# A change to a kernel

A Trainium2 kernel in raw Bass. Each change is traced through the code before it is run; then its result is given, and at the end why.

## The inputs

From the reference program:

~~~python
D_MODEL = 2048
BATCH = 1
SEQ = 256
DEPTH = 1
HEAD_DIM = 64
HEADS_PER_MIXER = 8
N_MIXERS = 4
MIX_WIDTH = N_MIXERS * HEADS_PER_MIXER * HEAD_DIM
D_FF = 4 * D_MODEL
QBLK = 128
EPS = 1e-6
NEG = -1e30
BIG = 1e30
N_BUCKETS = 32
MAX_EXACT = 16
MAX_DISTANCE = 4096
N_BIAS_HEADS = 3 * HEADS_PER_MIXER
NSA_KV_GROUPS = 2
NSA_Q_PER_GROUP = HEADS_PER_MIXER // NSA_KV_GROUPS
NSA_KV_WIDTH = NSA_KV_GROUPS * HEAD_DIM
NSA_CMP_LEN = 32
NSA_CMP_STRIDE = 16
NSA_CMP_HIDDEN = 256
NSA_SEL_LEN = 64
NSA_TOP_N = 16
NSA_WINDOW = 512
MOBA_BLOCK = 256
MOBA_TOPK = 3
LONGNET_PATTERNS = ((128, 1), (512, 4), (2048, 16))
GW = HEADS_PER_MIXER * HEAD_DIM
PROJ_SIZES = (
    GW, NSA_KV_WIDTH, NSA_KV_WIDTH, NSA_KV_WIDTH, NSA_KV_WIDTH, NSA_KV_WIDTH, NSA_KV_WIDTH, 3 * HEADS_PER_MIXER,
    GW, GW, GW,
    GW, GW, GW, HEADS_PER_MIXER,
    GW, GW, GW,
)
PROJ_WIDTH = 5920
GRID_W = 64
CTX_LEN = 256
HG_WIDTH = 1024
HY_WIDTH = D_MODEL - HG_WIDTH
HG_HEAD_DIM = 128
CHUNK = 64
def setup_inputs(seed=0):
    out = dict(first_inputs(seed))
    for name, value in second_inputs(seed + 1).items():
        if name != "x":
            out[name + "_2"] = value
    return out
def setup_inputs(seed=0):
    import zlib
    import numpy as np
    out = dict(_drawn_inputs(seed))
    spreads = {}
    factors = {'ctx_2': 8.0,
     'c_ctx_2': 8.0,
     'hgrn_lb_logits_2': 2.819,
     'hgrn_norm_g_2': 8.0,
     'hy_conv_b_2': 4.951,
     'flt_freq_2': 4.749,
     'norm2_g_2': 4.312}
    for name, (base, spread) in spreads.items():
        noise = np.random.default_rng([zlib.crc32(name.encode()), seed]).standard_normal(out[name].shape)
        drawn = base * np.exp(spread * noise) if base else spread * noise
        out[name] = __import__('jax').numpy.asarray(drawn.astype(out[name].dtype))
    for name, factor in factors.items():
        out[name] = (out[name] * factor).astype(out[name].dtype)
    return out
~~~

## The kernel

This version passes the check below. Parts that the changes do not touch are left out, as marked.

~~~python
import math
from contextlib import ExitStack
import numpy as np
import concourse.bass as bass
from concourse import mybir
from concourse.alu_op_type import AluOpType as ALU
F32 = mybir.dt.float32
F32R = mybir.dt.float32r
U32 = mybir.dt.uint32
ACT = mybir.ActivationFunctionType
AX = mybir.AxisListType
P = 128
T = 256
D = 2048
# ... lines 15 to 18 left out
EPS = 1e-6
# ... lines 20 to 43 left out
B_WIN, B_WOUT, B_MLP1, B_CTX, B_HY, B_HG, B_G, B_WOUT2, B_MLP2 = 0, 12, 16, 48, 56, 62, 70, 72, 76
N_BLOCKS = 109
B_LAST = 107
UPB = 8
# ... lines 48 to 56 left out
def block_chunks(b):
    return len(CHUNKS[b]) if b < B_WOUT else 3 if B_CTX <= b < B_HY else 2 if b >= B_LAST else 4
# ... lines 59 to 61 left out
F_SPEC = (16, 17, 24, 25)
F_ROOT = 28
C_SQUARE, C_ROOT = (5, 6, 9, 10), 11
# ... lines 65 to 72 stand in the diff
HY_DFT = (40, 42, 44, 46)
HY_CONV = (50, 51, 52, 53)
G2_ROWS = (4, 5, 6, 7)
# ... lines 76 to 101 left out
    add = np.where(d >= 0, 0.0, NEG) * np.ones((24, 1))
# ... lines 103 to 126 left out
def count(b, g, per, c=0):
    n = b * per + c
    return n if g is None else g * (GB * per) + n
def program(nc, a, out_n):
    ctx = ExitStack()
    with ctx:
        sems = {}
        def S(name):
            if name not in sems:
                sems[name] = ctx.enter_context(nc.semaphore(name))
            return sems[name]
# ... lines 138 to 146 left out
        X = at("x_res", 80 * K, [P, 2, D])
# ... lines 148 to 151 left out
        IDN = at("ident", o, [P, P])
        ONE = at("ones", o + 512, [P, T])
        STD = at("std", o + 1536, [P, T])
        RSTD = at("rstd", o + 2560, [P, T])
        GROW = at("gain_row", o + 1536, [P, 512])
        SIL = at("silu_c", o + 3584, [P, KC, 2])
        TINY = at("tiny", o + 3712, [P, 96])
# ... lines 159 to 161 left out
        LB = at("hg_lb", o + 5088, [P, 2, 8])
        SSP = at("ss_parts", o + 5152, [P, 8, 2, 4])
# ... lines 164 to 169 stand in the diff
        EX = at("att_e", A0 + 59 * K, [P, 2, 2, 384])
        PTS = at("att_pT", 64 * K, [P, 2, 384])
# ... lines 172 to 187 left out
        Y = at("y", A0, [P, 2, D])
# ... lines 189 to 249 left out
        G = [nc.alloc_psum_tensor(f"p_gemm{i}", [P, 2, 512], F32).ap() for i in range(2)]
        PBS = nc.alloc_psum_tensor("p_b", [P, 4, 512], F32).ap()
        PB = [PBS[:, i, :] for i in range(4)]
# ... lines 253 to 258 left out
        def cols512(t, m):
            return t[:, :, 512 * m:512 * m + 512]
# ... lines 261 to 269 left out
        WIN_SLOTS = UPB * B_WOUT
        START = [24] + [27 + 3 * u for u in range(1, NU)]
        unit_at = {s: u for u, s in enumerate(START)}
        SLOTS = START[-1] + D_PV + 1
# ... lines 274 to 300 left out
        OUT_SLOT, OUT_EARLY, MIX_FIRST = WIN_SLOTS, SLOTS - WIN_SLOTS, 84
# ... lines 302 to 312 left out
        def _(sp):
            def rows(w, k0, col, n):
                return w[bass.ds(k0, 4 * P), bass.ds(col, n)].rearrange("(k p) n -> p k n", p=P)
            def weight_tile(b, j, src):
                if b > 0:
                    sp.wait_ge(S("lo_ready"), count(b - 1, None, UPB, 2 * j + 2))
                sp.dma_start(RAW[:, j, :, 0:src.shape[-1]], src).then_inc(S(f"w_loaded{j}"), 16)
                ada_after(b, j)
            def ada_tile(n, q):
# ... lines 322 to 325 left out
                if n == 0 and q == 1:
                    sp.wait_ge(S("unit_used"), count(B_MLP1 - 1, None, UPB, 2))
                if n == ADA_STEP[B_HY - 1] and q == 0:
                    sp.wait_ge(S("tok_lo"), TURN0[5] + 8)
                if n > 0:
                    if q == 1 and n % 2 == 0:
                        sp.wait_ge(S("ada_used"), n // 2)
                    else:
                        sp.wait_ge(S("ada_summed"), count(n, None, UPB, 4 * q - 3))
# ... lines 335 to 354 left out
            sp.dma_start(IDN[:, :], a["ident"]).then_inc(S("ident_loaded"), 16)
            for b in range(B_WOUT):
                for j in range(4):
                    src = rows(a["w_in"], j * 4 * P, P * CH_AT[b], P * block_chunks(b))
                    if b == 0:
                        sp.dma_start(cols512(X, j), cols512(x_tok, j)).then_inc(S(f"x_loaded{j}"), 16)
# ... lines 361 to 381 left out
        def _(pool):
            n_own = [0]
            def own(ins):
                n_own[0] += 1
                ins.then_inc(S("pool_own"), 1)
                pool.wait_ge(S("pool_own"), n_own[0])
# ... lines 388 to 437 left out
            def gain_row(row, m):
# ... lines 439 to 441 left out
                elif row == 0 or m == 0:
                    pool.wait_ge(S("mix_gained"), 8 * row + 2 * m)
# ... lines 444 to 462 left out
            def ctx_piece(i):
# ... lines 464 to 468 left out
                else:
                    pool.wait_ge(S("tok_lo"), TURN0[3] + 2 * (i - 6) + 2)
                pool.dma_start(CX[i % 2][:, :, :], cols512(ctx_tok, i % 4)).then_inc(S(f"ctx_loaded{i % 2}"), 16)
# ... lines 472 to 518 left out
            pool.dma_start(GFB[:, :], a["gains"][2:3, :].to_broadcast([P, D])).then_inc(S("final_rows_loaded"), 16)
# ... lines 520 to 529 left out
        def _(act):
            n_own = [0]
            def own(ins):
                n_own[0] += 1
                ins.then_inc(S("act_own"), 1)
                act.wait_ge(S("act_own"), n_own[0])
            def hi(b, g, s):
                n = P * (block_chunks(b) if g is None else 4)
                if b == 0 and s == 0:
                    act.wait_ge(S("w_first"), 16)
                else:
                    act.wait_ge(S(f"w_loaded{s // 2}"), count(b + 1, g, 16))
                if g is not None or b > 0 or s >= 4:
                    act.wait_ge(S("unit_used"), count(b, g, UPB, s - 3))
                act.activation(WH[:, s % 4, :, 0:n], RAW[:, s // 2, 2 * (s % 2):2 * (s % 2) + 2, 0:n], ACT.Copy)\
                   .then_inc(S("hi_ready"), 1)
# ... lines 546 to 550 left out
            def squares(n, tb, col, src, junk):
                act.activation(junk, src, ACT.Square, accum_out=SSP[:, n, tb, col:col + 1]).then_inc(S("ctx_sq" if n == 3 else "sq"), 1)
            def root(n):
                act.wait_ge(S("ss"), n + 1)
                act.activation(RST[:, n, :], SSS[:, n, :], ACT.Sqrt, bias=prm("eps"), scale=1.0 / D).then_inc(S("std"), 1)
            def root_table():
                act.activation(TINY[:, 60:61], prm("eps"), ACT.Sqrt)
            def round_gain(n, j, gain):
                act.wait_ge(S("turned"), TURN0[n] + j + 1)
                for cc in range(2):
                    ins = act.activation(HH[:, 2 * j + cc, :], PB[j % 3][:, T * cc:T * cc + T], ACT.Identity,
                                         scale=prm(gain, 2 * j + cc))
                ins.then_inc(S("tok_hi"), 1)
            def round_mod(n, j, bank, u32, dst, gain, shift, col):
                act.wait_ge(S("turned"), TURN0[n] + j + 1)
                for cc in range(2):
                    c = 2 * j + cc
                    ins = act.activation(u32[:, cc, :], PB[bank][:, T * cc:T * cc + T], ACT.Identity,
                                         bias=MOD[:, shift + c, col:col + 1], scale=GSC[:, gain, c:c + 1])
                own(ins)
                act.activation(dst[:, 2 * j:2 * j + 2, :], u32, ACT.Copy).then_inc(S("tok_hi"), 1)
            act.wait_ge(S("prm_loaded"), 16)
            act.activation(TINY[:, 64:96], prm("c", 0, 32), ACT.Exp, scale=-1.0).then_inc(S("exp_c"), 1)
            round_gain(0, 0, "g_mix_pre")
            hi(0, None, 0)
            for s in range(1, 3):
                round_gain(0, s, "g_mix_pre")
                hi(0, None, s)
            hi(0, None, 3)
            def x0_squares(half):
                for piece in range(2 * half, 2 * half + 2):
                    act.wait_ge(S(f"x_loaded{piece}"), 16)
# ... lines 583 to 588 stand in the diff
                act.wait_ge(S("max_ready"), u + 1)
                for g in range(2):
                    act.activation(e[:, g, 0:n0], e[:, g, 0:n0], ACT.Exp, bias=top[:, g:g + 1], accum_out=total[:, g:g + 1])
# ... lines 592 to 594 left out
            def probs_out(u):
# ... lines 596 to 599 left out
                if PAIRS[u][0] == "cmp":
                    own(act.activation(PTS[0:NCMP0, :, 0:P], ps[0:NCMP0, :, 0:P], ACT.Copy))
                    act.activation(PTS[0:NCMP, :, P:T], ps[0:NCMP, :, P:T], ACT.Copy).then_inc(S("pT_out"), 1)
                else:
                    act.activation(PTS[:, :, :], ps[:, :, 0:384], ACT.Copy).then_inc(S("pT_out"), 1)
            def values_out(b):
                act.wait_ge(S("unit_used"), count(b + 1, None, UPB))
                act.wait_ge(S("rstd"), 1)
# ... lines 608 to 611 left out
            def mixed_top(m):
                if m == 1:
                    act.wait_ge(S("unit_used"), count(B_WOUT, None, UPB))
                act.wait_ge(S("att_out"), MIX_DONE[m])
                act.activation(O0H[:, :, :] if m == 0 else mix_part(HH, m), mix_src(m), ACT.Copy).then_inc(S("wo_hi"), 1)
            for s in range(SLOTS):
                if s == S_GELU:
                    act.wait_ge(S("gelu_arg"), 1)
                    act.activation(GT[:, 2, :], GT[:, 1, :], ACT.Exp, scale=-1.0).then_inc(S("gelu_exp"), 1)
# ... lines 621 to 626 left out
                if s == S_MISC + 2:
                    act.wait_ge(S("misc_nat"), 1)
                    act.activation(MISC[:, :, 0:24], MISC[:, :, 0:24], ACT.Exp, scale=-1.0).then_inc(S("gate_exp"), 1)
# ... lines 630 to 632 left out
                if s < WIN_SLOTS:
# ... lines 634 to 640 left out
                        if b in V_BLOCKS:
                            values_out(b)
                    if s in (5, 6):
# ... lines 644 to 649 stand in the diff
                        mixed_top(2)
                    slot(B_WOUT, None, s - OUT_SLOT)
                u = unit_at.get(s)
# ... lines 653 to 655 left out
            def window(n):
# ... lines 657 to 659 left out
                act.wait_ge(S("flt_loaded"), 16 * 3)
                act.activation(WIN[:, dc, :], DELTA[:, 512 * hf:512 * hf + 512], ACT.Exp, scale=prm("tneg", dc))\
                   .then_inc(S("flt_win"), 1)
# ... lines 663 to 669 stand in the diff
                        act.wait_ge(S("flt_arg"), n + 1)
                        act.activation(FA[:, :], FA[:, :], ACT.Sin).then_inc(S("flt_sin"), 1)
                    if r in F_WIN:
                        window(F_WIN.index(r))
                    if r in F_SPEC:
# ... lines 675 to 677 left out
                        own(act.activation(KR[:, f, 512 * hf:512 * hf + 512], PB[0][:, :], ACT.Copy))
                        act.activation(KI[:, f, 512 * hf:512 * hf + 512], PB[1][:, :], ACT.Copy).then_inc(S("flt_k_out"), 1)
# ... lines 680 to 698 stand in the diff
            def relu(b0, acts0, q):
                act.wait_ge(S("unit_used"), count(b0 + q + 1, None, UPB))
                act.wait_ge(S("act_lo"), acts0 + q)
                act.activation(R2[:, :, :], gview(q % 2), ACT.Relu).then_inc(gemm_read(q)[0], 1)
            def down_copy(b, m):
                act.wait_ge(S("unit_used"), count(b + 1, None, UPB))
                act.activation(cols512(Y, m), G[b % 2][:, :, :], ACT.Copy).then_inc(gemm_read(b)[0], 1)
            def sum_squares(n, m, src, ready, n_ready):
                act.wait_ge(S(ready), n_ready)
                for tb in range(2):
                    act.wait_ge(S("sq"), SQ0[n] + 2 * m + tb)
                    squares(n, tb, m, cols512(src, m)[:, tb, :], PB[2][:, :])
            def ctx_squares(i):
                act.wait_ge(S(f"ctx_loaded{i % 2}"), 16 * (i // 2 + 1))
                for tb in range(2):
                    squares(3, tb, i, CX[i % 2][:, tb, :], CX[i % 2][:, tb, :])
# ... lines 715 to 721 left out
            for g in range(GROUPS):
                b0, acts0 = B_MLP1 + GB * g, 4 * g
                for q in range(GB):
                    for s in range(UPB):
# ... lines 726 to 731 stand in the diff
                            relu(b0, acts0, q)
                        if g == GROUPS - 1 and q >= 4:
# ... lines 734 to 738 left out
                            if r == C_ROOT:
                                root(3)
# ... lines 741 to 743 left out
                            if q > 4 and s == 0:
                                sum_squares(4, q - 5, Y, f"gemm_read{(q - 1) % 2}", gemm_read(b0 + q - 1)[1])
# ... lines 746 to 753 left out
            def ctx_start(h):
                b = B_CTX + h
                act.wait_ge(S("unit_used"), count(b + 1, None, UPB))
# ... lines 757 to 762 left out
                act.activation(HVT[:, :, :], gview(b % 2)[:, 2:3, :], ACT.Copy).then_inc(gemm_read(b)[0], 1)
# ... lines 764 to 801 left out
            def middle_taps(i):
                b = B_HY + i
                act.wait_ge(S("unit_used"), count(b + 1, None, UPB))
                if i == 0:
                    act.wait_ge(S("unit_used"), count(B_HY, None, UPB))
# ... lines 807 to 816 left out
            def lat_start(h):
                b = B_HG + h
                act.wait_ge(S("unit_used"), count(b + 1, None, UPB))
# ... lines 820 to 830 left out
                act.activation(dst(HQ[:, :, :]), src(3), ACT.Copy).then_inc(gemm_read(b)[0], 1)
# ... lines 832 to 836 left out
            def lat_square(h):
                act.wait_ge(S("hg_o"), h + 1)
                act.activation(OSQ[:, :], PB[1][:, 0:T], ACT.Square).then_inc(S("hg_osq"), 1)
            def lat_log(h):
# ... lines 841 to 843 left out
                act.activation(ORS[:, :], PB[2][:, 0:T], ACT.Ln, bias=prm("eps"), scale=1.0 / P).then_inc(S("hg_oln"), 1)
            def lat_rstd(h):
                act.wait_ge(S("hg_oln"), h + 1)
                act.activation(ORS[:, :], ORS[:, :], ACT.Exp, scale=-0.5).then_inc(S("hg_ors"), 1)
# ... lines 848 to 869 left out
            def gate_exp(i):
                b = B_G + i
                act.wait_ge(S("unit_used"), count(b + 1, None, UPB))
                act.activation(quad(SG, i), gview(b % 2), ACT.Exp, scale=-1.0).then_inc(S("g_exp"), 1)
            def gate_sigmoid(i):
                act.wait_ge(S("g_clamped"), i + 1)
                own(act.activation(quad(SG, i), quad(SG, i), ACT.Ln, bias=ONE[:, 0:1]))
                act.activation(quad(SG, i), quad(SG, i), ACT.Exp, scale=-1.0).then_inc(S("g_sigmoid"), 1)
            def mixed_hi(q):
# ... lines 879 to 882 left out
                act.activation(quad(MH, q), quad(HX0, q) if q < 2 else quad(OH, q - 2), ACT.Copy).then_inc(S("m_hi"), 1)
# ... lines 884 to 896 left out
            def rows_out(dst, n):
                act.wait_ge(S("rows_mm"), n + 1)
                act.activation(dst, PB[n % 2][:, :], ACT.Copy).then_inc(S("rows_out"), 1)
# ... lines 900 to 909 left out
            for tb in range(2):
                act.wait_ge(S("x5_upd"), 4 + tb)
                act.wait_ge(S("sq"), SQ0[6] + 6 + tb)
# ... lines 913 to 916 left out
            def final_squares(m, cols, n_ready):
                act.wait_ge(S("x2_out"), n_ready)
                for tb in range(2):
                    act.wait_ge(S("sq"), SQ0[7] + 2 * m + tb)
                    act.activation(PB[2][:, 0:cols.stop - cols.start], X[:, tb, cols], ACT.Square, accum_out=SSF[:, tb, m:m + 1])\
                       .then_inc(S("sq"), 1)
# ... lines 923 to 948 left out
            for tb in range(2):
                act.wait_ge(S("x2_out"), 9 + tb)
                act.activation(G[0][:, tb, 256:512], X[:, tb, 1792:2048], ACT.Square, accum_out=SSF[:, tb, 4:5]).then_inc(S("sq"), 1)
            root(7)
            act.wait_ge(S("rstd"), 8)
            for m in range(2):
                act.wait_ge(S("final_gained"), m + 1)
                for tb in range(2):
                    piece = cols512(Y, m)[:, tb, :]
# ... lines 958 to 960 left out
        def _(dve):
            n_own = [0]
            def own(ins):
                n_own[0] += 1
                ins.then_inc(S("dve_own"), 1)
                dve.wait_ge(S("dve_own"), n_own[0])
            def lo(b, g, s):
                n = P * (block_chunks(b) if g is None else 4)
                dve.wait_ge(S("hi_ready"), count(b, g, UPB, s + 1))
                dve.tensor_tensor(WL[:, s % 4, :, 0:n], RAW[:, s // 2, 2 * (s % 2):2 * (s % 2) + 2, 0:n],
                                  WH[:, s % 4, :, 0:n].bitcast(F32), ALU.subtract).then_inc(S("lo_ready"), 1)
# ... lines 972 to 1001 left out
            def sum_parts(n, cols):
                dve.tensor_reduce(SSS[:, n, :], SSP[:, n, :, 0:cols], axis=AX.X, op=ALU.add).then_inc(S("ss"), 1)
            def inverse_root(n):
                dve.wait_ge(S("std"), n + 1)
                dve.reciprocal(RST[:, n, :], RST[:, n, :]).then_inc(S("rstd"), 1)
                dve.wait_ge(S("rstd"), n + 1)
            def scale_half(n, i):
                tb, half = i % 2, slice(D // 2 * (i // 2), D // 2 * (i // 2) + D // 2)
                dve.tensor_scalar(Y[:, tb, half], X[:, tb, half], RST[:, n, tb:tb + 1], None, ALU.mult).then_inc(S("scaled"), 1)
# ... lines 1011 to 1014 left out
            def rest_gain(n, j, gain):
                dve.wait_ge(S("tok_hi"), TURN0[n] + j + 1)
# ... lines 1017 to 1020 left out
                ins.then_inc(S("tok_lo"), 1)
            def rest_mod(n, j, u32, rest, top):
                dve.wait_ge(S("tok_hi"), TURN0[n] + j + 1)
                dve.tensor_tensor(rest[:, 2 * j:2 * j + 2, :], u32, top[:, 2 * j:2 * j + 2, :].bitcast(F32), ALU.subtract)\
                   .then_inc(S("tok_lo"), 1)
# ... lines 1026 to 1032 left out
            lo(0, None, 0)
            for s in range(1, 3):
                rest_gain(0, s, "g_mix_pre")
                lo(0, None, s)
            lo(0, None, 3)
            def tables():
                dve.wait_ge(S("tab_mm"), 1)
                dve.tensor_tensor(TAB[:, :], PB[3][0:24, 0:TABW], TADD[:, :], ALU.add).then_inc(S("tab_ready"), 1)
            def rstd_diagonals():
# ... lines 1042 to 1047 stand in the diff
            def rstd_row():
                dve.wait_ge(S("rstd_mm"), 1)
                dve.tensor_copy(RROW[:, :], PB[3][:, 0:T]).then_inc(S("rstd_row"), 1)
                dve.wait_ge(S("rstd_row"), 1)
            def project_out(b):
                n, first = block_chunks(b), CH_AT[b]
                m = 2 if b == V_HALF else n
                dve.wait_ge(S("unit_used"), count(b + 1, None, UPB))
# ... lines 1056 to 1274 left out
                dve.tensor_tensor(HB[:, dc, :], HB[:, dc, :], WIN[:, dc, :], ALU.add).then_inc(S("flt_ss"), 1)
            def mix_gained(m):
# ... lines 1277 to 1286 stand in the diff
                if r in F_TAP:
                    filter_taps(F_TAP.index(r))
# ... lines 1289 to 1291 left out
                if r % UPB == UPB - 1:
                    mix_gained(r // UPB)
# ... lines 1294 to 1310 stand in the diff
            def down_add(b, m, copied):
                dve.wait_ge(S("unit_used"), count(b + 1, None, UPB))
                if copied is not None:
                    dve.wait_ge(*gemm_read(copied))
                dve.tensor_tensor(cols512(Y, m), cols512(Y, m), G[b % 2][:, :, :], ALU.add).then_inc(gemm_read(b)[0], 1)
            def mlp_gained(m):
                dve.wait_ge(S("sq"), SQ0[4] + 2 * m + 2)
                dve.wait_ge(S("gain_loaded"), 16 * (4 + m + 1))
                dve.tensor_tensor(cols512(Y, m), cols512(Y, m), GROW[:, None, :].to_broadcast([P, 2, 512]), ALU.mult)\
# ... lines 1320 to 1337 left out
            for g in range(GROUPS):
                b0, acts0 = B_MLP1 + GB * g, 4 * g
                for q in range(GB):
                    b = b0 + q
                    for s in range(UPB):
                        r = UPB * (q - 4) + s if g == GROUPS - 1 else -1
                        if r in C_SCALE:
                            m = C_SCALE.index(r)
                            if m == 0:
                                inverse_root(3)
                            dve.wait_ge(S(f"ctx_loaded{m % 2}"), 16 * (2 + m // 2 + 1))
                            scale_piece(3, m, CX[m % 2], CX[m % 2])
# ... lines 1350 to 1355 stand in the diff
                        if r == 3:
                            modulation(0)
# ... lines 1358 to 1361 left out
                        if r == C_ROOT:
                            dve.wait_ge(S("ctx_sq"), 8)
                            sum_parts(3, 4)
# ... lines 1365 to 1388 left out
            for b in range(B_CTX, B_HY + 1):
                h = b - B_CTX - 1
                for s in range(UPB):
                    r = UPB * (b - B_CTX) + s
                    if h >= 0 and s == 0:
                        exp_z(h, B_CTX + h)
                    if r == U_SCALE[0]:
# ... lines 1396 to 1405 stand in the diff
                                                     ALU.mult, ALU.add).then_inc(S("x4_upd"), 1)
                    if r in U_SCALE:
                        m = U_SCALE.index(r)
                        if m >= 2:
                            dve.wait_ge(S("tok_lo"), TURN0[5] + 2 * m - 2)
                        scale_piece(5, m, UX[:, m % 2], cols512(X, m))
                    slot(b, None, s)
                    if r == 5:
                        dve.wait_ge(S("sq"), SQ0[5] + 8)
                        sum_parts(5, 4)
# ... lines 1416 to 1424 left out
            def side_taps(i):
# ... lines 1426 to 1434 left out
                dve.tensor_copy(TINY[:, 62:63], ONE[:, 0:1]).then_inc(S("hy_taps"), 1)
                dve.tensor_copy(TINY[:, 63:64], ONE[:, 0:1]).then_inc(gemm_read(b)[0], 1)
# ... lines 1437 to 1563 left out
            for b in range(B_WOUT2, B_MLP2):
# ... lines 1565 to 1571 left out
                dve.wait_ge(S("unit_used"), count(b + 1, None, UPB))
                dve.wait_ge(S("rows_out"), m + 1)
                if m < 3:
# ... lines 1575 to 1577 left out
                    dve.tensor_tensor(cols512(X, m), cols512(X, m), XADD[:, :, :], ALU.add).then_inc(S("x5_upd"), 1)
                else:
                    for tb in range(2):
# ... lines 1581 to 1586 left out
                        x_piece = cols512(X, m)[:, tb, :]
                        dve.tensor_tensor(x_piece, x_piece, XADD[:, tb, :], ALU.add).then_inc(S("x5_upd"), 1)
            dve.wait_ge(S("sq"), SQ0[6] + 8)
# ... lines 1590 to 1604 left out
            def down_gained(b, m):
                dve.wait_ge(S("unit_used"), count(b + 1, None, UPB))
# ... lines 1607 to 1609 left out
                dve.tensor_tensor(cols512(X, m), cols512(X, m), XADD[:, :, :], ALU.add).then_inc(S("x2_out"), 1)
            def down_folded(b, m):
# ... lines 1612 to 1615 left out
                dve.tensor_tensor(cols512(X, m), cols512(X, m), cols512(Y, m), ALU.add).then_inc(S("x2_out"), 1)
            def down_half(b):
                cols = slice(1536, 1792)
                dve.wait_ge(S("unit_used"), count(b + 1, None, UPB))
# ... lines 1620 to 1622 left out
                dve.tensor_tensor(X[:, :, cols], X[:, :, cols], XADD[:, :, 0:256], ALU.add).then_inc(S("x2_out"), 1)
            def down_last(b):
                dve.wait_ge(S("unit_used"), count(b + 1, None, UPB))
                for tb in range(2):
                    own(dve.tensor_tensor(XADD[:, tb, 256:512], G[b % 2][:, tb, 0:256], G2B[:, 1792:2048], ALU.mult))
                    dve.tensor_tensor(X[:, tb, 1792:2048], X[:, tb, 1792:2048], XADD[:, tb, 256:512], ALU.add).then_inc(S("x2_out"), 1)
# ... lines 1629 to 1649 left out
            dve.wait_ge(S("sq"), SQ0[7] + 10)
            dve.tensor_reduce(SSS[:, 7, :], SSF[:, :, :], axis=AX.X, op=ALU.add).then_inc(S("ss"), 1)
            inverse_root(7)
            dve.wait_ge(S("final_gained"), 4)
            for tb in range(2):
                piece = cols512(Y, 2)[:, tb, :]
                ins = dve.tensor_scalar(piece, piece, RST[:, 7, tb:tb + 1], None, ALU.mult)
            ins.then_inc(S("final_dve"), 1)
            for tb in range(2):
                piece = Y[:, tb, 1536:1792]
# ... lines 1660 to 1664 left out
        def _(pe):
            readers = [None, None, None, None]
            def bank(i, reader, n):
                if readers[i]:
                    pe.wait_ge(S(readers[i][0]), readers[i][1])
                readers[i] = (reader, n)
                return PB[i]
            def gemm_half(b, g, s, kk, top, rest, ready=None):
                n = block_chunks(b) if g is None else 4
                if kk == 0:
# ... lines 1675 to 1678 left out
                    pe.wait_ge(S("lo_ready"), count(b, g, UPB, s + 1))
# ... lines 1680 to 1686 left out
                if kk == 1:
                    ins.then_inc(S("unit_used"), 1)
            def project_half(b, s, kk):
# ... lines 1690 to 1692 left out
                if kk == 0:
                    if s == 0:
                        pe.wait_ge(*gemm_read(b - 2))
                    pe.wait_ge(S("lo_ready"), count(b, None, UPB, s + 1))
# ... lines 1697 to 1711 left out
                if kk == 1:
                    ins.then_inc(S("unit_used"), 1)
# ... lines 1714 to 1716 left out
            def gemm_tokens(b, s, top, rest, ready=None):
                n = P * block_chunks(b)
                if ready is not None:
                    pe.wait_ge(S(ready[0]), ready[1] + (MIX_NEED[s] if b == B_WOUT else s // 2 + 1))
                if s == 0:
                    pe.wait_ge(*gemm_read(b - 2))
                pe.wait_ge(S("lo_ready"), count(b, None, UPB, s + 1))
# ... lines 1724 to 1730 left out
                ins.then_inc(S("unit_used"), 1)
# ... lines 1732 to 1750 left out
            def turn(n, j, i, src, cols, n_scaled, reader):
                bank(i, reader, TURN0[n] + j + 1)
                pe.wait_ge(S("scaled"), SCALED0[n] + n_scaled)
                for cc in range(2):
                    for tb in range(2):
# ... lines 1756 to 1763 stand in the diff
            def keep_busy(i, n):
                if readers[i]:
                    pe.wait_ge(S(readers[i][0]), readers[i][1])
                for _ in range(n):
                    pe.matmul(PB[i][:, 0:T], ONE[:, 0:P], ONE[:, :], start=True, stop=True)
            def turn_first(j):
                bank(j % 3, "tok_lo", TURN0[0] + j + 1)
                pe.wait_ge(S(f"x_loaded{j // 2}"), 16)
                for cc in range(2):
                    for tb in range(2):
                        ins = pe.transpose(PB[j % 3][:, T * cc + P * tb:T * cc + P * tb + P],
                                           X[:, tb, T * j + P * cc:T * j + P * cc + P], IDN[:, :])
                ins.then_inc(S("turned"), 1)
# ... lines 1777 to 1781 left out
            def tables():
                pe.wait_ge(S("tab_in_loaded"), 48)
                pe.matmul(bank(3, "tab_ready", 1)[0:24, 0:TABW], REL[:, :], ONEHOT[:, :], start=True, stop=True).then_inc(S("tab_mm"), 1)
            def rstd_row():
                pe.wait_ge(S("rstd_diag"), 1)
                pe.matmul(bank(3, "rstd_row", 1)[:, 0:T], ONE[:, 0:P], GROW[:, 0:T], start=True, stop=True).then_inc(S("rstd_mm"), 1)
# ... lines 1788 to 1873 left out
            for s in range(SLOTS):
                def half(kk):
# ... lines 1876 to 1906 left out
            def filter_hidden(n):
                if n == 0:
                    pe.wait_ge(S("flt_zw_loaded"), 16 * 3)
                    pe.matmul(bank(0, "flt_arg", 1)[0:FHID, 0:T], FW[0:FEMB, 0, :], ZT[:, :], start=True, stop=True).then_inc(S("flt_mm"), 1)
                else:
                    pe.wait_ge(S("flt_sin"), 1)
                    pe.matmul(bank(0, "flt_arg", 2)[0:FHID, 0:T], FW[:, 1, :], FA[:, :], start=True, stop=True).then_inc(S("flt_mm"), 1)
# ... lines 1914 to 1921 left out
            def filter_spectrum(n):
# ... lines 1923 to 1929 left out
                if f == 1:
                    if hf == 0:
                        bank(2, "flt_root", 1)
                    for cc in range(4):
                        for dc in range(2):
                            ins = pe.matmul(PB[2][:, 4 * hf + cc:4 * hf + cc + 1], HB[:, dc, P * cc:P * cc + P], ONE[:, 0:1],
                                            start=dc == 0, stop=dc == 1)
                    ins.then_inc(S("flt_norm"), 1)
            for r in range(UPB * (B_MLP1 - B_WOUT)):
                b, s = B_WOUT + r // UPB, r % UPB
                if r >= OUT_EARLY:
                    gemm_mixed(b, s)
                if r in F_MM:
                    filter_hidden(F_MM.index(r))
                if r in F_TAP:
# ... lines 1945 to 1953 stand in the diff
                else:
                    gemm_tokens(b, s, AH, AL, ("act_lo", acts0) if q == 4 else None)
            for g in range(GROUPS):
                for q in range(GB):
                    b = B_MLP1 + GB * g + q
# ... lines 1959 to 1965 stand in the diff
                            turn_piece(3, C_TURN.index(UPB * (q - 4) + s))
            def turn_heads(n):
# ... lines 1968 to 1970 left out
                for i in (0, 2):
                    bank(i, "hg_nat", n + 1)
                for z in range(2):
                    pe.transpose(PB[2][:, P * z:P * z + P], HVT[:, 0, P * z:P * z + P], IDN[:, :])
                for z in range(2):
                    for i in range(2):
                        col = T * z + P * i
                        ins = pe.transpose(PB[0][:, col:col + P], KE[:, z, P * i:P * i + P], IDN[:, :])
# ... lines 1979 to 1986 left out
            for b in range(B_CTX, B_HY + 1):
                h = b - B_CTX - 1
                for s in range(UPB):
                    r = UPB * (b - B_CTX) + s
                    if b < B_HY:
                        if r == 0:
                            pe.wait_ge(S("tok_lo"), TURN0[3] + 8)
                        gemm_unit(b, None, s, HH, HL)
                    else:
                        if s == 0:
                            pe.wait_ge(S("tok_lo"), TURN0[5] + 8)
# ... lines 1998 to 2105 left out
            def gain_rows(n, section, m):
                ps = bank(n % 2, "rows_out", n + 1)
                for i in range(4):
                    c = 16 * section + 4 * m + i
                    ins = pe.matmul(ps[:, P * i:P * i + P], MOD[:, c, 0:1].to_broadcast([P, P]), IDN[:, :], start=True, stop=True)
                ins.then_inc(S("rows_mm"), 1)
            for b in range(B_WOUT2, B_MLP2):
                m = b - B_WOUT2
                for s in range(UPB):
# ... lines 2115 to 2117 left out
                    if s == 2:
                        if m:
                            pe.wait_ge(S("x5_upd"), m)
                        else:
                            pe.wait_ge(S("mod_ready"), 2)
# ... lines 2123 to 2136 stand in the diff
                            m = G2_ROWS.index(s)
                            if m == 0:
                                pe.wait_ge(S("mod_ready"), 4)
# ... lines 2140 to 2197 left out
~~~

## The check

Each version is built for the chip and then run in the instruction-level simulator with its race detector on. The run must end, and the outputs must be finite and agree with the reference within bounds. A version can fail by a data race, a semaphore race, a deadlock, NaN or inf, wrong values, a read of memory that it has not written, or a refusal by the build. The simulator fills memory that was never written with NaN and refuses most reads of bytes that still belong to an earlier tile.

## Change 1, to the kernel above

~~~diff
--- before.py
+++ after.py
@@ -65,8 +65,8 @@
 C_SCALE = (13, 15, 19, 22)
 C_TURN = (14, 15, 16, 17, 20, 21, 23, 24)
 TURN0 = {0: 0, 2: 8, 3: 16, 5: 24, 6: 32}
-SCALED0 = {2: 0, 3: 4, 5: 12, 6: 20}
-SQ0 = {0: 0, 2: 4, 3: 0, 4: 8, 5: 16, 6: 24, 7: 32}
+SCALED0 = {3: 0, 5: 8, 6: 16}
+SQ0 = {0: 0, 2: 4, 3: 0, 4: 12, 5: 20, 6: 28, 7: 36}
 U_SCALE = (6, 11, 19, 29)
 U_TURN = (9, 14, 20, 25, 30, 36, 41, 46)
 HY_TURN = (36, 37, 38, 39)
@@ -164,6 +164,7 @@
         SSS = at("ss_sums", o + 5408, [P, 8, 2])
         RST = at("ss_rstd", o + 5472, [P, 8, 2])
         A0 = -(-(o + 5568) // 256) * 256
+        MS0, STD0, LAG = TINY[:, 36:38], TINY[:, 38:40], TINY[:, 40:42]
         SSF = TINY[:, 24:34].rearrange("p (z c) -> p z c", z=2)
         PJ = at("proj", A0, [P, NCHUNK, T])
         BX = at("att_bias", A0 + 47 * K, [P, HEADS, 384])
@@ -583,6 +584,11 @@
                 for tb in range(2):
                     cols = slice(D // 2 * half, D // 2 * half + D // 2)
                     squares(0, tb, half, X[:, tb, cols], Y[:, tb, cols])
+            def scale_x0(half, factor):
+                for tb in range(2):
+                    piece = X[:, tb, D // 2 * half:D // 2 * half + D // 2]
+                    ins = act.activation(piece, piece, ACT.Copy, scale=factor[:, tb:tb + 1])
+                ins.then_inc(S("x_scaled"), 1)
             def softmax(u):
                 n0, n1 = widths(u)
                 e, top, total = EX[:, u % 2, :, :], soft(u, "max"), soft(u, "sum")
@@ -644,6 +650,9 @@
                         x0_squares(s - 5)
                     if s == 7:
                         root(0)
+                    if s in (12, 13):
+                        act.wait_ge(S("rstd"), 1)
+                        scale_x0(s - 12, RST[:, 0, :])
                 else:
                     if s == WIN_SLOTS:
                         mixed_top(1)
@@ -663,7 +672,7 @@
             for b in range(B_WOUT, B_MLP1):
                 for s in range(UPB):
                     r = UPB * (b - B_WOUT) + s
-                    if r >= OUT_EARLY:
+                    if OUT_EARLY <= r < UPB * 4 - 1:
                         slot(b, None, s)
                     if r in (F_SIN[0], F_SIN[1]):
                         n = F_SIN.index(r)
@@ -680,19 +689,23 @@
                     if r == F_ROOT:
                         act.wait_ge(S("flt_norm"), 2)
                         act.activation(INVN[:, :], PB[2][:, 0:8], ACT.Sqrt, scale=0.5).then_inc(S("flt_root"), 1)
+                if b == B_MLP1 - 1:
+                    act.wait_ge(S("unit_used"), count(b + 1, None, UPB))
                 for tb in range(2):
-                    act.wait_ge(S("mix_gained"), 2 * (b - B_WOUT) + tb + 1)
-                    ins = act.activation(G[b % 2][:, tb, :], G[b % 2][:, tb, :], ACT.Square,
+                    junk = PB[3][:, :]
+                    if b < B_MLP1 - 1:
+                        act.wait_ge(S("mix_gained"), 2 * (b - B_WOUT) + tb + 1)
+                        junk = G[b % 2][:, tb, :]
+                    ins = act.activation(junk, G[b % 2][:, tb, :], ACT.Square,
                                          accum_out=SSP[:, 1, tb, b - B_WOUT:b - B_WOUT + 1])
+                    if b == B_MLP1 - 1 and tb == 0:
+                        own(ins)
                 ins.then_inc(gemm_read(b)[0], 1)
             root(1)
-            for i in range(4):
-                act.wait_ge(S("x1_upd"), i + 1)
-                tb, half = i % 2, slice(D // 2 * (i // 2), D // 2 * (i // 2) + D // 2)
-                squares(2, tb, i // 2, X[:, tb, half], Y[:, tb, half])
-            root(2)
             for j in range(3):
                 round_gain(2, j, "g_mlp_pre")
+                if j == 1:
+                    hi(B_MLP1, None, 3)
             def relu_rounded(acts0, q):
                 act.wait_ge(S("relu2_ready"), acts0 + q)
                 act.activation(quad(AH, q - 1), R2[:, :, :], ACT.Copy).then_inc(S("act_hi"), 1)
@@ -726,6 +739,12 @@
                         slot(b0 + q, None, s)
                         if g == 0 and q == 0 and s + 3 < 8:
                             round_gain(2, s + 3, "g_mlp_pre")
+                        if g == 0 and q == 1:
+                            squares(2, s % 2, s // 2, cols512(X, s // 2)[:, s % 2, :], cols512(Y, s // 2)[:, s % 2, :])
+                        if g == 0 and q == 2 and s == 1:
+                            root(2)
+                        if g == 0 and q == 2 and s in (2, 3):
+                            scale_x0(s - 2, STD0)
                         if s == 1 and 1 <= q <= 4:
                             relu_rounded(acts0, q)
                         if s == UPB - 1 and q < 4:
@@ -1042,6 +1061,8 @@
                 dve.wait_ge(S("sq"), SQ0[0] + 4)
                 sum_parts(0, 2)
                 inverse_root(0)
+                own(dve.tensor_scalar(MS0, SSS[:, 0, :], 1.0 / D, EPS, ALU.mult, ALU.add))
+                dve.tensor_tensor(STD0, MS0, RST[:, 0, :], ALU.mult)
                 for tb in range(2):
                     ins = dve.tensor_scalar(GROW[:, P * tb:P * tb + P], IDN[:, :], RST[:, 0, tb:tb + 1], None, ALU.mult)
                 ins.then_inc(S("rstd_diag"), 1)
@@ -1277,10 +1298,10 @@
                 b = B_WOUT + m
                 dve.wait_ge(S("unit_used"), count(b + 1, None, UPB))
                 dve.wait_ge(S("gain_loaded"), 16 * (m + 1))
-                for tb in range(2):
+                for tb in (0, 1) if m < 3 else (1, 0):
                     dve.tensor_tensor(cols512(Y, m)[:, tb, :], G[b % 2][:, tb, :], GROW[:, :], ALU.mult).then_inc(S("mix_gained"), 1)
             for r in range(UPB * (B_MLP1 - B_WOUT)):
-                if r >= OUT_EARLY:
+                if OUT_EARLY <= r < UPB * 4 - 1:
                     slot(B_WOUT + r // UPB, None, r % UPB)
                 if r in F_MM:
                     sine_arg(F_MM.index(r))
@@ -1294,17 +1315,28 @@
             dve.wait_ge(*gemm_read(B_MLP1 - 1))
             sum_parts(1, 4)
             inverse_root(1)
-            for i in range(4):
-                tb, half = i % 2, slice(D // 2 * (i // 2), D // 2 * (i // 2) + D // 2)
-                dve.scalar_tensor_tensor(X[:, tb, half], Y[:, tb, half], RST[:, 1, tb:tb + 1], X[:, tb, half],
-                                         ALU.mult, ALU.add).then_inc(S("x1_upd"), 1)
-            dve.wait_ge(S("sq"), SQ0[2] + 4)
-            sum_parts(2, 2)
-            inverse_root(2)
-            for i in range(4):
-                scale_half(2, i)
+            own(dve.tensor_tensor(RST[:, 1, :], RST[:, 1, :], RST[:, 0, :], ALU.mult))
+            dve.wait_ge(S("x_scaled"), 2)
+            def x1_piece(m):
+                for tb in range(2):
+                    x_piece = cols512(X, m)[:, tb, :]
+                    dve.scalar_tensor_tensor(x_piece, cols512(Y, m)[:, tb, :], RST[:, 1, tb:tb + 1], x_piece, ALU.mult, ALU.add)\
+                       .then_inc(S("x1_upd"), 1)
+            x1_piece(0)
+            x1_piece(1)
             for j in range(3):
                 rest_gain(2, j, "g_mlp_pre")
+                if j:
+                    x1_piece(1 + j)
+            lo(B_MLP1, None, 3)
+            def lagged_norm():
+                dve.wait_ge(S("sq"), SQ0[2] + 8)
+                own(dve.tensor_reduce(SSS[:, 2, :], SSP[:, 2, :, 0:4], axis=AX.X, op=ALU.add))
+                dve.tensor_tensor(SSS[:, 2, :], SSS[:, 2, :], MS0, ALU.mult).then_inc(S("ss"), 1)
+            def lag():
+                inverse_root(2)
+                own(dve.tensor_tensor(LAG, RST[:, 2, :], RST[:, 2, :], ALU.mult))
+                own(dve.tensor_tensor(LAG, LAG, MS0, ALU.mult))
             def relu_rest(acts0, q):
                 dve.wait_ge(S("act_hi"), acts0 + q)
                 dve.tensor_tensor(quad(AL, q - 1), R2[:, :, :], quad(AH, q - 1).bitcast(F32), ALU.subtract).then_inc(S("act_lo"), 1)
@@ -1350,6 +1382,10 @@
                         slot(b, None, s)
                         if b == B_MLP1 and s + 3 < 8:
                             rest_gain(2, s + 3, "g_mlp_pre")
+                        if b == B_MLP1 + 2 and s == 0:
+                            lagged_norm()
+                        if b == B_MLP1 + 2 and s == 2:
+                            lag()
                         ada_step(b, s)
                         if s == 1 and 1 <= q <= 4:
                             relu_rest(acts0, q)
@@ -1396,10 +1432,14 @@
                         inverse_root(5)
                     if r == 0:
                         mlp_gained(3)
-                        sum_parts(4, 4)
+                        own(dve.tensor_reduce(SSS[:, 4, :], SSP[:, 4, :, 0:4], axis=AX.X, op=ALU.add))
+                        own(dve.tensor_tensor(SSS[:, 4, :], SSS[:, 4, :], LAG, ALU.mult))
+                        dve.tensor_tensor(SSS[:, 4, :], SSS[:, 4, :], LAG, ALU.mult).then_inc(S("ss"), 1)
                     if r in (1, 2, 3):
                         if r == 1:
                             inverse_root(4)
+                            own(dve.tensor_tensor(RST[:, 4, :], RST[:, 4, :], LAG, ALU.mult))
+                            dve.wait_ge(S("x_scaled"), 4)
                         for i in range(3 * (r - 1), min(8, 3 * r)):
                             x_piece = cols512(X, i // 2)[:, i % 2, :]
                             dve.scalar_tensor_tensor(x_piece, cols512(Y, i // 2)[:, i % 2, :], RST[:, 4, i % 2:i % 2 + 1], x_piece,
@@ -1756,8 +1796,16 @@
                         ins = pe.transpose(PB[i][:, T * cc + P * tb:T * cc + P * tb + P],
                                            src[:, tb, cols + P * cc:cols + P * cc + P], IDN[:, :])
                 ins.then_inc(S("turned"), 1)
-            def turn_full(n, j, reader):
-                turn(n, j, j % 3, Y, T * j, 2 * (j // (2 if n == 6 else 4)) + 2, reader)
+            def turn_x1(j):
+                bank(j % 3, "tok_lo", TURN0[2] + j + 1)
+                pe.wait_ge(S("x1_upd"), 2 * (j // 2) + 2)
+                for cc in range(2):
+                    for tb in range(2):
+                        ins = pe.transpose(PB[j % 3][:, T * cc + P * tb:T * cc + P * tb + P],
+                                           X[:, tb, T * j + P * cc:T * j + P * cc + P], IDN[:, :])
+                ins.then_inc(S("turned"), 1)
+            def turn_u2(j):
+                turn(6, j, j % 3, Y, T * j, 2 * (j // 2) + 2, "tok_hi")
             def turn_piece(n, j):
                 src = CX[(j // 2) % 2] if n == 3 else UX[:, (j // 2) % 2, :, :]
                 turn(n, j, j % 2 if n == 3 else 1, src, T * (j % 2), 2 * (j // 2) + 2, "tok_hi")
@@ -1945,9 +1993,9 @@
                     filter_taps(F_TAP.index(r))
                 if r in F_SPEC:
                     filter_spectrum(F_SPEC.index(r))
-            keep_busy(1, 28)
+            keep_busy(1, 9)
             for j in range(3):
-                turn_full(2, j, "tok_lo")
+                turn_x1(j)
             def mlp_block(b, q, s, acts0, ready=None):
                 if q < 4:
                     gemm_unit(b, None, s, HH, HL, ready)
@@ -1959,7 +2007,7 @@
                     for s in range(UPB):
                         mlp_block(b, q, s, 4 * g, ("tok_lo", TURN0[2]) if b == B_MLP1 else None)
                         if b == B_MLP1 and s + 3 < 8:
-                            turn_full(2, s + 3, "tok_lo")
+                            turn_x1(s + 3)
                         if s == ADA_AT:
                             ada_total(b)
                         if g == GROUPS - 1 and UPB * (q - 4) + s in C_TURN:
@@ -2123,14 +2171,14 @@
                         gain_rows(m, 2, m)
             keep_busy(0, 12)
             for j in range(3):
-                turn_full(6, j, "tok_hi")
+                turn_u2(j)
             for g in range(GROUPS):
                 for q in range(GB):
                     b = B_MLP2 + GB * g + q
                     for s in range(UPB):
                         mlp_block(b, q, s, 4 * g + 4 * GROUPS, ("tok_lo", TURN0[6]) if b == B_MLP2 else None)
                         if b == B_MLP2 and s + 3 < 8:
-                            turn_full(6, s + 3, "tok_hi")
+                            turn_u2(s + 3)
                         if s == ADA_AT:
                             ada_total(b)
                         if g == 2 and q == 1 and s in G2_ROWS:
~~~

### Trace

1. Hunks, in order.
 - Offsets: `SCALED0` loses n=2. `SQ0` moves 4 up from n=4 on.
 - `MS0, STD0, LAG` become `TINY[:, 36:42]`.
 - ACT: new `scale_x0`, called at slots 12 and 13 with `RST[:, 0, :]` (X in place, semaphore `x_scaled`).
 - ACT and DVE: slot r=31 is dropped. `hi(B_MLP1, None, 3)` and `lo(B_MLP1, None, 3)` come later.
 - ACT: the last w_out block is squared without `mix_gained`, junk in `PB[3]`. The n=2 squares move to MLP block q=1, `root(2)` to q=2 s=1, and the rescale by `STD0` to q=2 s=2,3.
 - DVE: `MS0`, `STD0`; order (1, 0) in `mix_gained(3)`; X updates by column piece; `lagged_norm`, `lag`; LAG correction of n=4.
 - PE: `turn_x1` transposes X and waits `x1_upd`. `turn_u2` keeps n=6. `keep_busy` drops from 28 to 9.

2. Counters. `scaled` loses the four increments of `scale_half(2, i)`, so n=3,5,6 start at 0, 8, 16: eight pieces each for n=3 and n=5. `sq` has 4 from n=0. The new n=2 squares run s=0..7, one each, giving 4..12, and `SQ0[4]` is 12. Each later base is 4 above its old value. `ss` and `std` still go 0, 1, 2, 3 in order, so `root(2)` waits for 3 and `root(3)` for 4. The counts agree.

3. Algebra. Let r0 be `RST[:, 0]`. X becomes x·r0. `RST[:, 1]` is multiplied by r0, so the update gives x1·r0. `MS0` = SSS0/D + EPS = 1/r0². The sum of squares of x1·r0 times `MS0` is the sum for x1, so r2 is right. The MLP input is too large by r0/r2, and with squared relu (the names `relu` and `R2`) its output is too large by (r0/r2)². `LAG` = r2²·MS0 is the inverse. The n=4 sum takes LAG twice and its reciprocal root takes LAG once. `STD0` = MS0·r0 = 1/r0 restores X. Values agree up to rounding.

4. Does `scale_x0(0, RST)` at slot 12 overwrite X under a reader? PE reads X in `turn_first(0..7)`. ACT's token rounding waits for `turned`; the later round_gain calls of n=0 are partly unprinted, but the passing kernel's tokens all come from those transposes. `x0_squares` is on ACT at slots 5 and 6, and the wait `rstd >= 1` at slot 12 covers it, since DVE waits for `sq` 4 before `inverse_root(0)`. DVE takes `dve.wait_ge(S("x_scaled"), 2)` before its first `x1_piece`. Could the wait `rstd >= 1` at slot 12 hang? `root(0)` is on ACT at slot 7. The DVE slot of `rstd_diagonals` is not printed, and that block 2 (slot 16) needs bank G[0] back from block 0, whose evacuation uses the rstd row, does not settle it for slot 12.

5. Legality. `ACT.Copy` with a `[P,1]` scale: an ACTIVATE takes scale as a pointer operand, and both X and the factor are in SBUF. No rule printed forbids it for Copy. `tensor_scalar` with two immediates is ordinary. Columns 36 to 41 of TINY fit in 96 columns and miss the printed 24:34 and 60:96; other users of TINY would be in left-out lines.

6. Same-engine reads on DVE. `MS0` is followed by `own`, then read for `STD0`. `STD0` has no increment itself, but the later `rstd_diag` increment follows it on DVE's FIFO, and ACT reads it after `ss >= 3`. `RST[:, 1]` is read after the `rstd >= 2` wait inside `inverse_root` and its product is closed by `own`. In `lag`, both products are wrapped in `own`. At r=0 the first two SSS4 steps are wrapped, and the last increments `ss`, which ACT waits for. The `RST[:, 4]` product is wrapped too.

7. Slot r=31. The initial units 0..3 put a slot's cast four ahead, so r=31 was unit (B_MLP1, 3), matching the moved `hi` and `lo`. `hi` waits for `unit_used` at 16·8+0=128, already taken by ACT. Could it deadlock? ACT does round_gain j=0, j=1, `hi`, j=2. DVE does rest_gain 0, 1, piece 2, rest_gain 2, piece 3, `lo`. PE's `turn_x1(2)` needs `x1_upd` 4, from pieces 0 and 1, issued before any rest_gain. `turn_x1(4)` needs 6 and `turn_x1(7)` needs 8. No cycle appears.

8. Removed waits. The n=2 squares no longer wait for `x1_upd`. ACT's `round_gain(2, 7, ...)` waits `turned` 16, and PE's transpose 7 waited `x1_upd >= 8`; X is complete and Y's last read is done before the squares at q=1 write Y. Rescaling at q=2 follows `root(2)`'s wait `ss >= 3`, which DVE raises after those squares, and PE's transposes were awaited. DVE waits `x_scaled >= 4` before the `x4_upd` updates of X.

9. q=2 order. DVE runs `lagged_norm` at s=0 on `sq >= 12`, the last eight from ACT's q=1. ACT's `root(2)` at s=1 waits `ss >= 3`. DVE's `lag` at s=2 waits `std >= 3`. DVE's casts at s=1 and 2 need only ACT casts that precede or follow `root(2)` without needing `lag`. No loop of waits.

10. Last w_out block, bank G[1]. ACT no longer waits for `mix_gained` 7 and 8. Can PE overwrite G[1] while DVE still reads? Block 17 would need `gemm_read(15)`, now ACT's alone, but PE has by then waited for `x1_upd`, incremented by DVE after both gain products. Does DVE read Y piece 3 too early? The `rstd` and `dve_own` waits lie between, on later DVE instructions. Two squares share junk `PB[3]`, separated by `own(ins)`. Later PE writes of `PB[3]` come after `x1_upd`, hence after ACT's squares through `gemm_read`. Earlier readers of bank 3 are partly unprinted.

11. Same place: do ACT and DVE read one bank together? ACT takes tb=0 then 1; DVE takes 1 then 0. They begin on different banks of G[1], but nothing orders ACT's tb=1 after DVE's tb=1. The Trainium skill, on PSUM, counts even two reads of one bank and quadrant by two engines as a collision. Both start from the same `unit_used` value. The gain row for m=3 is requested after `mix_gained` 6, a block earlier, so it is probably present, and equal-sized accesses then swap banks at nearly the same time. No bytes change, so a byte-level race needs a write and there is none; the bank rule leaves a real residual risk.

12. Weighing: the scaling algebra, counters, waits and order close on printed lines. The riskiest new access is ACT's unguarded read of G[1] beside DVE's; the reversed loop `for tb in (0, 1) if m < 3 else (1, 0)` separates the starts, and `x1_upd` closes the overwrite. The swap is not ordered, so a bank conflict is the first failure to expect if one comes. The forecast is a pass, with moderate confidence.

Verdict before the run: it passes the check (chance of passing: 60 in 100).

### Result

The version failed with a data race.

~~~text
PsumBankConflict: PSUM bank conflict (core 0): DVE READ(p_gemm1) and the earlier Activation READ(p_gemm1) both use PSUM bank 2, partitions 0-31, and nothing orders them: the earlier instruction is Activation instruction #318 and engine DVE is only synchronized with Activation instructions through #317.
Prior Instruction I-2391 : ACT Activation wait:S[unit_used]>=128 out=[dt.float32@p_b_set+1536:[[2048, 128], [1, 512]], dt.float32@ss_parts_68_set+11:[[64, 128], [1, 1]]] in=[dt.float32@p_gemm1_set:[[1024, 128], [1, 512]], 0, 1, 0] func=ActivationFunctionType.Square  update:S[act_own]++1
Current Instruction I-6346 : DVE TensorTensor out=[dt.float32@y_94_set+1536:[[4096, 128], [1, 512]]] in=[dt.float32@p_gemm1_set:[[1024, 128], [1, 512]], dt.float32@gain_row_61_set:[[512, 128], [1, 512]]] op=AluOpType.mult  update:S[mix_gained]++1
~~~

## Trying a fix

Step 11 found the place: ACT #318 squares `p_gemm1` half 0 (bank 2) while the second `mix_gained(3)` product on DVE reads it. Half 1 lacks order too. Each engine's second read must await the other's first: a new semaphore for DVE, `mix_gained` 7 for ACT.

~~~diff
--- before.py
+++ after.py
@@ -700,5 +700,7 @@
                                          accum_out=SSP[:, 1, tb, b - B_WOUT:b - B_WOUT + 1])
                     if b == B_MLP1 - 1 and tb == 0:
-                        own(ins)
+                        ins.then_inc(S("wo_last_sq"), 1)
+                        act.wait_ge(S("wo_last_sq"), 1)
+                        act.wait_ge(S("mix_gained"), 2 * (b - B_WOUT) + 1)
                 ins.then_inc(gemm_read(b)[0], 1)
             root(1)
@@ -1300,4 +1302,6 @@
                 dve.wait_ge(S("gain_loaded"), 16 * (m + 1))
                 for tb in (0, 1) if m < 3 else (1, 0):
+                    if m == 3 and tb == 0:
+                        dve.wait_ge(S("wo_last_sq"), 1)
                     dve.tensor_tensor(cols512(Y, m)[:, tb, :], G[b % 2][:, tb, :], GROW[:, :], ALU.mult).then_inc(S("mix_gained"), 1)
             for r in range(UPB * (B_MLP1 - B_WOUT)):
~~~

Each engine signals its first half before waiting for the other, so the swap is ordered and cannot deadlock. ACT's wait on `wo_last_sq` keeps the two writes of `PB[3]` apart. `mix_gained` 7 is the half-1 product, and increment 8 follows it on DVE. The added semaphore should fit. The main risk is a later fault hidden by the first, in `PB[3]`, the X rescaling or left-out users of `TINY`; a pass is still likelier. Chance of passing: 77 in 100.

The patched version passed the check.

The run confirms that ordering both halves clears the reported conflict and that no further fault appears in this check; the patched version was not run on a chip. The patch cures the fault. The first halves may still overlap, but each engine's second half now waits for the other's first, so the unguarded start of ACT's second square is given up. ACT's wait for `mix_gained` 7 was not tested alone. The three earlier blocks keep their printed wait.

## Why change 1 failed

The rule that decides the case is in the Trainium skill's page on PSUM: two engines on one bank and quadrant at the same time collide, reads against reads included, so an order between them is needed.

Before the change, `act.wait_ge(S("mix_gained"), 2 * (b - B_WOUT) + tb + 1)` put each of ACT's squares after DVE's product on that half. On a chip the page measures ACT-read with DVE-read on one bank as `PSUM_COLLISION` with mostly wrong data when they overlap; that timing was not run here.

The trace in hindsight. Step 11 found the place and cited the read-against-read rule. It then leaned on opposite orders with equal sizes to keep the engines mostly apart, and let the absence of a write lower the risk. Equal sizes give no order, and `dve.wait_ge(S("gain_loaded"), 16 * (m + 1))` on DVE alone already lets the starts slip. Step 11 named only the half-1 pair; the pair reported is half 0, ACT first and DVE second. The half-1 pair is equally unordered in the printed code, and the patched version orders it too.

Step 12 rightly named a bank conflict as the first failure to expect, yet it forecast a pass on the ground that the reversed loop "separates the starts", which orders nothing. Its claim that waits and order "close on printed lines" is also too strong: nothing orders the two pairs of reads, and steps 4 and 10 themselves name lines that are not printed. Step 1 lists the removed wait and step 10 follows its removal, but step 10 checks overwrites, Y and `PB[3]`, and leaves the read order that the wait had given to step 11. Of the other figures, 128 for `unit_used`, the `SQ0` bases and `x1_upd` 4 and 8 hold on a recount.

To carry over. When a change drops a wait between two engines' accesses to one PSUM bank and quadrant, reads included, demand for each such pair some other order from the first access to the second; different starting banks and equal durations order nothing.
